# A change to a kernel

A Trainium2 kernel in raw Bass. Each change is traced through the code before it is run; then its result is given, and at the end why.

## The inputs

From the reference program:

~~~python
D_MODEL = 1024
BATCH = 1
SEQ = 1024
DEPTH = 1
MIX_WIDTH = D_MODEL
PLE_DIM = 256
DA_WIDTH = MIX_WIDTH // 2
DA_HEADS = 4
DA_V_DIM = DA_WIDTH // DA_HEADS
DA_HEAD_DIM = DA_V_DIM // 2
ROT_DIM = DA_HEAD_DIM // 4
ROPE_THETA = 500000.0
Q_BLOCK = 128
HG_WIDTH = MIX_WIDTH - DA_WIDTH
HG_HEADS = 4
HG_KEY_DIM = HG_WIDTH // HG_HEADS
HG_VAL_DIM = HG_WIDTH // HG_HEADS
CHUNK = 64
D_FF = 2816
CONV_WIDTH = 3
EPS = 1e-6
IN_SPLIT_SIZES = (
    DA_HEADS * 2 * DA_HEAD_DIM,
    DA_HEADS * 2 * DA_HEAD_DIM,
    DA_HEADS * DA_V_DIM,
    HG_HEADS * HG_KEY_DIM,
    HG_HEADS * HG_KEY_DIM,
    HG_HEADS * HG_KEY_DIM,
    HG_HEADS * HG_VAL_DIM,
    HG_HEADS * HG_VAL_DIM,
)
IN_COLS = sum(IN_SPLIT_SIZES)
IN_SPLIT_POINTS = tuple(int(c) for c in np.cumsum(IN_SPLIT_SIZES)[:-1])
HEAD_DIM = 64
CONV_HEADS = 4
ATTN_HEADS = 8
SGU_HEADS = 4
CONV_W = CONV_HEADS * HEAD_DIM
ATTN_W = ATTN_HEADS * HEAD_DIM
SGU_W = SGU_HEADS * HEAD_DIM
D_MIX = CONV_W + ATTN_W + SGU_W
def setup_inputs(seed=0):
    out = dict(first_inputs(seed))
    for name, value in second_inputs(seed + 1).items():
        if name != "x":
            out[name + "_2"] = value
    return out
def setup_inputs(seed=0):
    import zlib
    import numpy as np
    out = dict(_drawn_inputs(seed))
    spreads = {}
    factors = {'lam_q1': 64.0,
     'hg_lb_gamma': 3.104,
     'ffn_conv_b': 5.149,
     'norm_ple_g': 6.537,
     'q_norm_g_2': 5.144,
     'k_norm_g_2': 7.132,
     'sgu_norm_g_2': 6.376,
     'sgu_b_2': 4.696,
     'norm3_g_2': 36.358}
    for name, (base, spread) in spreads.items():
        noise = np.random.default_rng([zlib.crc32(name.encode()), seed]).standard_normal(out[name].shape)
        drawn = base * np.exp(spread * noise) if base else spread * noise
        out[name] = jnp.asarray(drawn.astype(out[name].dtype))
    for name, factor in factors.items():
        out[name] = (out[name] * factor).astype(out[name].dtype)
    return out
~~~

## The kernel

This version passes the check below. Parts that the changes do not touch are left out, as marked.

~~~python
import itertools
from contextlib import ExitStack
import numpy as np
import concourse.bass as bass
from concourse import mybir
F32 = mybir.dt.float32
F32R = mybir.dt.float32r
I32 = mybir.dt.int32
ALU = mybir.AluOpType
ACT = mybir.ActivationFunctionType
AX_X = mybir.AxisListType.X
P = 128
T = 1024
HALF = 512
KT = 8
FT = 22
# ... lines 17 to 19 left out
HEADS = 4
# ... lines 21 to 72 left out
Q_MIX, Q_FFN, Q_PLE, Q_1, Q_2, Q_3 = range(0, 6 * KT, KT)
H_MIX, H_PLE, H_1, H_3 = range(0, 4 * KT, KT)
E_A22, E_S1, E_S3, E_A11, E_S2, E_A12, E_S4 = range(7)
B_OF = ("T4", "T1", "T3", "B11", "T2", "B21", "B22")
BANK = (0, 1, 2, 3, 4, 3, 4)
BANK_FIRST = (0, 4, 1, 6, 5, 6, 5)
COMB = {"T4": 0, "T1": 1, "T3": 2, "T2": 3}
KORD = (0, 4, 1, 5, 2, 6, 3, 7)
KFIN = (4, 5, 6, 7, 0, 1, 2, 3)
DORD = (E_A22, E_A11, E_S1, E_A12, E_S3, E_S2, E_S4)
SUMS = (E_S1, E_S3, E_S2, E_S4)
HIDDEN = ("T4", "T1", "T3", "T2", "B11", "B21", "B22")
KPAIR = KT // 2
SQ_POOL = (0, 6)
# ... lines 87 to 89 left out
T_ALL = 15
# ... lines 91 to 93 left out
        self.turn, self.n_pairs = turn, n_pairs
# ... lines 95 to 112 left out
        self.before = [max([m for m in range(n) if self.slot[m] == self.slot[n]], default=None)
                       for n in range(self.entries)]
# ... lines 115 to 182 left out
FF1 = Plan(0, FT, (2, 2, 2, 2, 3), None, ((0, (1, 3, 0, 2)), (4, (3, 2, 0, 1)), (19, (1, 2, 0, 3)), (26, (1, 2, 3, 0))))
# ... lines 184 to 235 left out
def bass_two_blocks(nc, io):
    ctx = ExitStack()
    with ctx:
        def at(name, cols, off, dt=F32, parts=P):
            shape = [parts, *cols] if isinstance(cols, tuple) else [parts, cols]
            return nc.alloc_sbuf_tensor_at(name, shape, dt, offset=SBUF_BASE + off)
        def sem(name):
            return ctx.enter_context(nc.semaphore(name))
        KB = 1024
# ... lines 245 to 254 left out
        TMP = 188 * KB
        pad_a = at("pad_a", (2, 1032), TMP)
        sq = at("sq", (2, 1032), TMP)
        c_buf = at("c_buf", T, TMP + 8256)
        ss = at("ss", T, TMP + 8256 + 4096)
# ... lines 260 to 354 left out
        class Operands:
# ... lines 356 to 370 left out
            def block(self, name, j, low):
                if name == "B11":
                    return self.first[j][low][:, :]
                if name in ("B21", "B22"):
                    c = HALF * (name == "B22")
                    return self.lower[j][low][:, c:c + HALF]
                return self.comb[j][low][:, COMB[name], :]
# ... lines 378 to 380 left out
        of1 = Operands("fa", ((0, 8, 32, 36, 40, 42), (120, 24, 64, 44, 84, 86), (48, 104, 16, 92, 20, 22),
                              (56, 96, 76, 68, 72, 74)), (112, 116), ((24, 48), (0, 8), (56, 16)), (-7, 32),
                       ((80, 82, 88, 90), (40, 42, 44, 46)), (84,))
        of2 = Operands("fb", ((0, 8, 16, 20, 24, 26), (28, 36, 44, 48, 52, 54), (56, 96, 72, 76, 64, 66),
                              (104, 120, 80, 84, 68, 70)), (88, 92), ((28, 36), (0, 8), (56, 44)), (-7, 16),
                       ((88, 90, 92, 94),), ())
        def last_sum(q):
# ... lines 388 to 393 stand in the diff
        pad = at("pad", 1032, TMP)
        def entry_square(n):
            return sq[:, 0, 0:T] if n == 2 else of1.square[(0, 1, 0, 0, 1, 0, 1, 0)[n]][:, :]
# ... lines 397 to 400 left out
        ps = ctx.enter_context(nc.psum_tensor("ps", [P, 8, HALF], F32))
        def banks(a, n=2):
            return ps[:, a:a + n, :].rearrange("p a b -> p (a b)")
        gate_row, conv, upper = banks(5), banks(5), ps[:, 7, :]
        x_back = nc.dram_tensor("x_back", (P, KT, T), F32, kind="Internal").ap()
        qk_factors = nc.dram_tensor("qk_factors", (HEADS - 1, 4, 4, T // 4), F32, kind="Internal").ap()
        hidden = [nc.dram_tensor(f"hidden{ff.turn}", (ff.n_mids, P, 7, HALF), F32, kind="Internal").ap()
                  for ff in (FF1, FF2)]
# ... lines 409 to 414 left out
        w_split = sem("w_split")
# ... lines 416 to 422 left out
        sq_ready = sem("sq_ready")
        ss_ready = sem("ss_ready")
# ... lines 425 to 510 left out
        t_stage = sem("t_stage")
        t_hi = sem("t_hi")
        t_lo = sem("t_lo")
# ... lines 514 to 545 left out
        e_out = sem("e_out")
        block = ctx.enter_context(nc.Block())
        @block.sync
        def _(sp_):
# ... lines 550 to 613 left out
            def weights(name, u0, n, cols=(T, T), first=0, skip=0):
                src = io[name]
# ... lines 616 to 658 left out
            def load_down(ff, of, name, m, i):
# ... lines 660 to 681 left out
                src = io[name][2 * m + i % 2, :, i // 2 * HALF:(i // 2 + 1) * HALF]
# ... lines 683 to 690 left out
            def load_block(ff, of, n):
# ... lines 692 to 700 left out
                src = hidden[ff.turn][ms[0]:ms[-1] + 1, :, HIDDEN.index(B_OF[DORD[at_]]), :]
                sp_.dma_start(of.wait_[n % 2][:, 0:len(ms), :], src.rearrange("m p t -> p m t")
                              ).then_inc(block_in[n % 2], 16)
            def load_emb(ff, name, v, h):
# ... lines 705 to 711 left out
                elif h:
                    sp_.wait_ge(e_lo, ff.entry(ff.n_pairs - 1, E_A22) + 1)
                    sp_.wait_ge(s_ready, ff.sum_no["pair", ff.n_pairs - 1, E_S1])
                else:
                    sp_.wait_ge(e_lo, ff.entry(ff.n_pairs - 1, E_S3) + 1)
                sp_.dma_start(quarter[2 + h], io[name][v, :, h * HALF:(h + 1) * HALF]
                              ).then_inc(quarter_in[2 + h], 16)
            def load_p(ff, name, k):
                sp_.wait_ge(f_full, ff.done(ff.n_pairs - 1, E_S1))
# ... lines 721 to 762 left out
            def spread_qk_factors(p):
# ... lines 764 to 767 left out
                for t in range(2):
                    for hh in range(2):
                        src = qk_factors[p - 1, :, 2 * t + hh, :].rearrange("(o r) c -> o r c", o=1)
                        sp_.dma_start(spread_qk[64 * hh:64 * hh + 64, t, :].rearrange("p (r c) -> p r c", r=4),
                                      src.to_broadcast([64, 4, T // 4])).then_inc(qk_fac_in, 16)
# ... lines 773 to 783 left out
        def _(pool):
# ... lines 785 to 826 left out
            def sums_of_squares(q, k):
                pool.wait_ge(sq_ready, q + k + 1)
                if k:
# ... lines 830 to 836 stand in the diff
                    pool.wait_ge(w_hi_done, u + 1)
                    nc.gpsimd.tensor_tensor(w_lo[:, s, 0:cols], w_raw[:, s, 0:cols],
                                            w_hi[:, s, 0:cols].bitcast(F32), ALU.subtract).then_inc(w_split, 1)
                    if ff.turn == 0 and u == u0 + 1:
                        low(ff, ff.entry(0, E_A22), quarter[3])
                    if u0 + 2 <= u < u0 + 2 + SQ_POOL[ff.turn]:
                        sums_of_squares(q, u - u0 - 2)
            def low(ff, e, src):
                r = ff.place(e)
                pool.wait_ge(e_hi_done, e + 1)
                nc.gpsimd.tensor_tensor(ring(w_lo, r), src, ring(w_hi, r).bitcast(F32),
                                        ALU.subtract).then_inc(e_lo, 1)
            def feed_forward(ff, of, u0):
# ... lines 850 to 860 left out
                for q in range(ff.n_pairs):
# ... lines 862 to 866 left out
                    elif ff.turn:
                        pool.wait_ge(e_lo, FF1.down_entry(FF1.groups[-1][0], E_S4) + 1)
# ... lines 869 to 872 left out
                    if q == 0 and ff.turn:
                        pool.wait_ge(t_stage, STAGES + 3)
# ... lines 875 to 880 left out
                    if q == 0:
                        pool.wait_ge(t_stage, STAGES * (ff.turn + 1))
# ... lines 883 to 893 left out
                def down_low(m, i):
                    jj = ff.depth_of[m]
                    src = {E_A22: of.raw[jj][3], E_S3: of.raw[jj][2], E_A11: of.raw[jj][0],
                           E_A12: of.raw[jj][1]}.get(i, of.sums[jj][:, :])
                    low(ff, ff.down_entry(m, i), src)
                def combine(m, i):
                    jj = ff.depth_of[m]
                    total, (q0, q1, q2, q3) = of.sums[jj][:, :], of.raw[jj]
                    if i == E_S1:
# ... lines 903 to 907 left out
                        elif jj == 0:
                            pool.wait_ge(e_lo, ff.entry(ff.n_pairs - 1, E_S4) + 1)
                        tt(total, q2, q3, ALU.add).then_inc(s_ready, 1)
                    elif i == E_S3:
                        loaded(("down", m), 0)
                        pool.wait_ge(s_ready, ff.sum_no["down", m, E_S1])
                        tt(q2, q0, q2, ALU.subtract).then_inc(s_ready, 1)
                    elif i == E_S2:
                        pool.wait_ge(e_lo, ff.down_entry(m, E_S1) + 1)
                        tt(total, total, q0, ALU.subtract).then_inc(s_ready, 1)
                    else:
                        loaded(("down", m), 1)
                        pool.wait_ge(e_lo, ff.down_entry(m, E_S2) + 1)
                        tt(total, total, q1, ALU.subtract).then_inc(s_ready, 1)
# ... lines 922 to 947 left out
        def _(pe):
# ... lines 949 to 966 left out
            def gemm_half(u, hf, s, hi, lo, nk, wait_k=None, first=0, end=None):
# ... lines 968 to 1030 left out
            def row_sums(*sources, first=0, more=False):
                for n, src in enumerate(sources):
                    ends = n + 1 == len(sources)
                    for half, ones in enumerate((lower_rows, upper_rows)):
                        for r in range(4):
                            c = 2 * r + half
                            last = mm(ps[32 * r:32 * r + 32, 7, first:first + P], ones, src[:, c * P:(c + 1) * P],
                                      start=half == 0 and n == 0, stop=half == 1 and ends and not more,
                                      skip_group_check=True)
                if more:
                    for r in range(4):
                        last = mm(ps[32 * r:32 * r + 32, 7, first:first + P], guard[:, 32 * r:32 * r + 32],
                                  ident[:, :], start=False, stop=True, skip_group_check=True)
                last.then_inc(st_sum, 1)
# ... lines 1045 to 1071 left out
            def product(ff, of, q, i):
# ... lines 1073 to 1078 left out
                elif q:
                    if q == 1 and i in (2, 3):
                        pe.wait_ge(rstd_ready, 5 if ff.turn else 2)
# ... lines 1082 to 1087 stand in the diff
                i = DORD[at_]
                n = 7 * g + at_
                ms = ff.groups[g]
                pe.wait_ge(block_lo, ff.block0 + n + 1)
                if n == 0:
                    pe.wait_ge(hid_ready, 22 + 2 * ff.n_pairs if ff.turn else ff.n_pairs)
                elif n == 1:
                    pe.wait_ge(e_out, 2 * KT * ff.turn + KT)
                    pe.wait_ge(f_read, 7 * (ff.pair0 + ff.n_pairs))
# ... lines 1097 to 1114 left out
            def embed(ff, v):
                n = ff.pair0 + ff.n_pairs - 1
                for h in range(2):
                    r = ff.place(ff.emb_entry(v, h))
                    pe.wait_ge(e_lo, ff.emb_entry(v, h) + 1)
                    for t in range(2):
                        for hf in range(2):
                            e = KT * v + 4 * h + 2 * t + hf
                            if e >= 4 and v == 0:
                                pe.wait_ge(e_out, 2 * KT * ff.turn + e - 3)
                            elif v == 0:
                                pe.wait_ge(f_read, 7 * n + (5 if e < 3 else 6))
                            elif e >= KT + 3:
                                pe.wait_ge(e_out, 2 * KT * ff.turn + e - 2)
# ... lines 1129 to 1144 left out
            def feed_forward(ff, of, u_last, n_stat, ss_count):
                t0 = T_ALL * ff.turn
                for first, end in ((0, 2), (2, 3)):
                    for i in range(4):
# ... lines 1149 to 1152 left out
                        for j in range(first, end):
                            pe.wait_ge(t_lo, t0 + T_USED[j])
                            product_step(ff, of, 0, i, j, BANK_FIRST[i], j == 0, False, False)
                for i in LAST:
                    pe.wait_ge(t_lo, t0 + T_LAST[i])
# ... lines 1158 to 1171 stand in the diff
                        product(ff, of, q, i)
                        if q == 1 and i == 0:
# ... lines 1174 to 1180 left out
            for k in range(KT + 2):
# ... lines 1182 to 1188 left out
                if k == KT:
                    pe.wait_ge(param_in, 32)
                    pe.wait_ge(ss_ready, KT)
# ... lines 1192 to 1356 left out
            row_sums(hkd_flat)
# ... lines 1358 to 1367 left out
            for u in range(U_OUTH + 1, U_OUTH + KT):
                for hf in range(2):
                    for k in range(HEADS):
# ... lines 1371 to 1387 stand in the diff
                    gemm_loop(u0, KT, a_hi, a_lo, KT, first=1)
                    return
# ... lines 1390 to 1396 left out
            embedding(N_PLE, Q_PLE, H_PLE, U_PLE, 0)
# ... lines 1398 to 1401 left out
            def second_unit(hf, first, end):
# ... lines 1403 to 1411 left out
            pe.wait_ge(ss_ready, Q_1 + KT)
# ... lines 1413 to 1560 left out
        def _(dve):
            tt = nc.vector.tensor_tensor
            ts = nc.vector.tensor_scalar
            stt = nc.vector.scalar_tensor_tensor
            steps = [0]
            def step(ins):
                ins.then_inc(dve_step, 1)
                steps[0] += 1
                dve.wait_ge(dve_step, steps[0])
# ... lines 1570 to 1651 left out
            def first_sum(k):
                dve.wait_ge(sq_ready, k + 1)
                if k:
                    dve.wait_ge(ss_ready, k)
                tt(ss[:, :], ss[:, :], sq[:, k % 2, 0:T], ALU.add).then_inc(ss_ready, 1)
# ... lines 1657 to 1677 left out
            def row_max(h, qt, m):
# ... lines 1679 to 1683 left out
                ts(rows[:, m, 1:2], rows[:, m, 0:1], -0.125, None, ALU.mult).then_inc(max_ready, 1)
# ... lines 1685 to 1710 left out
            def low(h, t, m):
                dve.wait_ge(qk_high, 4 * h + 2 * (1 - t) + m + 1)
                r, o = slice(64 * m, 64 * m + 64), slice(64 * (1 - m), 64 * (1 - m) + 64)
                hi = (dkk if t else dqs)[h % 2][m][r, :].bitcast(F32)
                ins = tt(dkl[h % 2][r, :] if t else dqs[h % 2][m][o, :], dq[h % 2][r, t, :], hi, ALU.subtract)
                if m:
                    ins.then_inc(qk_low, 1)
# ... lines 1718 to 1728 left out
            for h in range(HEADS):
# ... lines 1730 to 1735 left out
                for qt in range(KT):
# ... lines 1737 to 1748 left out
                    if h + 1 < HEADS:
# ... lines 1750 to 1754 left out
                        elif qt == 4:
                            for part in range(3):
                                rotate(h + 1, 0, part)
                        elif qt == 5:
# ... lines 1759 to 1770 stand in the diff
            def hg_norm(h, bank=None):
                if bank is None:
# ... lines 1773 to 1775 left out
                step(stt(mix[:, HEADS + h, :], mix[:, HEADS + h, :], col("hgn"),
                         spread_g[:, :] if bank is None else banks(bank), ALU.mult, ALU.mult))
# ... lines 1778 to 1792 left out
            for h in range(HEADS):
# ... lines 1794 to 1804 left out
                def decay_pairs(l):
                    src, first = decays(l)
# ... lines 1807 to 1852 left out
                def decay(l, g):
                    hs, n = 1 << l, HALF >> (l + 1)
                    src, first = decays(l)
# ... lines 1856 to 1924 left out
            def add_to_x(u, k, old=None, bank=0):
                for hf in range(2):
                    c = slice(hf * HALF, (hf + 1) * HALF)
# ... lines 1928 to 1946 stand in the diff
                step(stt(t1, a[:, 0:HALF], gk, t3, ALU.mult, ALU.subtract))
                step(stt(t2, b[:, HALF:T], g4, t1, ALU.mult, ALU.add))
                step(stt(t3, b[:, HALF:T], g4, t3, ALU.mult, ALU.subtract))
                stt(t4, b[:, 0:HALF], g4, t2, ALU.mult, ALU.subtract).then_inc(t_stage, 1)
            def lows(of, which, jj, gain):
                k = jj
                t0 = T_ALL * which + 3 * jj
# ... lines 1954 to 1960 stand in the diff
                dve.wait_ge(t_hi, t0 + 1)
                stt(of.first[jj][1][:, :], x[:, k, 0:HALF], col(gain, k), of.first[jj][0][:, :].bitcast(F32),
                    ALU.mult, ALU.subtract).then_inc(t_lo, 1)
                if jj == KPAIR - 1:
                    for name, high in (("T3", 5), ("T4", 6), ("T2", 6)):
                        one(name, high)
# ... lines 1967 to 1972 stand in the diff
            def lower_low(of, which, jj, gain):
                k4 = jj + KPAIR
# ... lines 1975 to 1994 stand in the diff
                    tt(total, squares[0], squares[1], ALU.add).then_inc(ss_ready, 2)
                else:
                    dve.wait_ge(ss_ready, q + n)
                    tt(ss[:, :] if n == KT - 1 else total, total, squares[n % 2], ALU.add).then_inc(ss_ready, 1)
            def out_projection(u0, turn, of, gain):
                def scaled(k):
                    dve.wait_ge(x_in[k], 16 * turn)
                    step(stt(x[:, k, :], x[:, k, :], col("final", k), rstd[:, :], ALU.mult, ALU.mult))
                nc.vector.memset(ss[:, :], 0.0).then_inc(ss_zero, 1)
                dve.wait_ge(xf_ready, 2)
                scaled(KORD[0])
                for n in range(KT):
                    add_to_x(u0 + n, KORD[n], bank=2 if n in (1, KT - 1) else 0)
                    if n < 5:
                        scaled(KORD[n + 1])
                    elif n == 5:
                        scaled(KORD[6])
                        scaled(KORD[7])
                    dve.wait_ge(acc_free, half_no(u0 + n, 1))
                    if n in (2, 4):
                        lows(of, 1, n // 2 - 1, gain)
                    elif n in (1, 3):
                        staged(of, n // 2, gain)
                    elif n == 5:
                        dve.wait_ge(b_free, 1)
                        staged(of, 2, gain)
                        lows(of, 1, 2, gain)
                staged(of, 3, gain)
# ... lines 2023 to 2029 stand in the diff
                    n = ff.added(g, at_, c)
                    row, hf = {E_S1: (c + KPAIR, 1), E_A12: (c, 0), E_S4: (c, 1)}.get(i, (c + KPAIR, 0))
# ... lines 2032 to 2040 left out
            def block_low(ff, of, n):
                g = n // 7
                if g < len(ff.groups):
                    d = len(ff.groups[g])
                    hi, lo = of.ring[n % 3]
                    dve.wait_ge(block_hi, ff.block0 + n + 1)
                    tt(lo[:, 0:d, :], of.wait_[n % 2][:, 0:d, :], hi[:, 0:d, :].bitcast(F32),
                       ALU.subtract).then_inc(block_lo, 1)
            x11, x12 = x[:, 0:KPAIR, 0:HALF], x[:, 0:KPAIR, HALF:T]
            x21, x22 = x[:, KPAIR:KT, 0:HALF], x[:, KPAIR:KT, HALF:T]
# ... lines 2051 to 2053 left out
            def downs(ff, of, h, gain):
                def low(k):
                    dve.wait_ge(h_hi, h + KFIN.index(k) + 1)
                    stt(a_lo[:, k, :], x[:, k, :], col(gain, k), a_hi[:, k, :].bitcast(F32), ALU.mult,
                        ALU.subtract).then_inc(h_lo, 1)
                def add_up(n):
                    add_square((Q_PLE, Q_3)[ff.turn], n, banks((5, 2)[ff.turn]), [sq[:, r, 0:T] for r in range(2)])
                for g in range(len(ff.groups)):
                    for at_ in range(7):
                        if g + 1 == len(ff.groups) and at_ == 6:
                            for j in range(2):
                                r = slice(2 * j, 2 * j + 2)
                                dve.wait_ge(x_add, ff.added(g, 5, 2 * j + 1))
# ... lines 2067 to 2072 left out
                        block_low(ff, of, 7 * g + at_ + 3)
                low(4)
                low(5)
                dve.wait_ge(x_add, ff.add_end)
                add_up(1)
                low(6)
# ... lines 2079 to 2083 left out
                for n in range(KPAIR + 1, KT):
                    add_up(n)
            def hidden_sums(m):
                b11, b12, b21, b22 = (hbuf[:, n // 2, n % 2 * HALF:(n % 2 + 1) * HALF] for n in range(4))
                t4, t1, t3, t2 = (hcomb[:, n, :] for n in range(4))
                if m:
                    dve.wait_ge(hid_out, 48 * m)
                step(tt(t1, b11, b12, ALU.subtract))
                step(tt(t2, b22, t1, ALU.add))
                step(tt(t3, b22, b12, ALU.subtract))
                tt(t4, b21, t2, ALU.subtract).then_inc(hid_comb, 1)
            def lower_row(ff, q, between, first, second):
                n = 7 * (ff.pair0 + q)
                bk = BANK if q else BANK_FIRST
                dve.wait_ge(p1_out, ff.pair0 + q + 1)
# ... lines 2099 to 2105 stand in the diff
                tt(first, ps[:, bk[E_A22], :], between, ALU.add).then_inc(f_read, 1)
                tt(second, between, ps[:, bk[E_S1], :], ALU.subtract).then_inc(f_read, 1)
                tt(uv[:, 1, :], uv[:, 0, :], ps[:, bk[E_S1], :], ALU.subtract).then_inc(f_read, 1)
                dve.wait_ge(f_read, n + 5)
            for n in range(KT):
                k = KORD[n]
                dve.wait_ge(acc_free, half_no(U_OUT + n, 1))
# ... lines 2113 to 2125 stand in the diff
            def gated_tile(q):
                n = 7 * q
                bk = BANK if q else BANK_FIRST
                gate = pad[:, 1:T + 1]
                left, right = pad[:, 1:HALF + 1], pad[:, HALF + 1:T + 1]
                if q == 0:
                    lower_row(FF1, q, right, left, right)
# ... lines 2133 to 2135 left out
                else:
                    lower_row(FF1, q, right, gate_row[:, 0:HALF], gate_row[:, HALF:T])
                    if q + 1 == FF1.n_pairs:
                        block_low(FF1, of1, 0)
                    tt(gate, gate_row, rstd[:, :], ALU.mult).then_inc(gated, 1)
                dve.wait_ge(f_full, FF1.done(q, E_A12))
                tt(uv[:, 0, :], ps[:, bk[E_A12], :], rstd[:, 0:HALF], ALU.mult).then_inc(f_read, 1)
                dve.wait_ge(f_full, FF1.done(q, E_S4))
# ... lines 2144 to 2151 left out
                step(stt(conv, gate, col("conv_w1", q), conv, ALU.mult, ALU.add))
                stt(conv, pad[:, 2:T + 2], col("conv_w2", q), conv, ALU.mult, ALU.add).then_inc(conv_done, 1)
                if q in (2, 4, 6, 8):
                    differences(slice(q // 2 - 1, q // 2))
                dve.wait_ge(act_done, q + 1)
# ... lines 2157 to 2168 stand in the diff
            def final_low(k):
                dve.wait_ge(h_hi, H_1 + k + 1)
                stt(a_lo[:, k, :], x[:, k, :], dcol("fin_n1", k), a_hi[:, k, :].bitcast(F32), ALU.mult,
                    ALU.subtract).then_inc(h_lo, 1)
            def add_squares(k):
                dve.wait_ge(sq_ready, Q_1 + k + 1)
                tt(fss[:, :, :], fss[:, :, :], (fsq, fsq2)[k == KT - 2][:, :, :], ALU.add).then_inc(ss_ready, 1)
                dve.wait_ge(ss_ready, Q_1 + k + 1)
            def embedding(u0, turn, rs):
# ... lines 2178 to 2180 left out
                dve.wait_ge(ss_ready, Q_PLE + KT if turn == 0 else Q_3 + KT)
                dve.wait_ge(e_out, 2 * KT * (turn + 1))
# ... lines 2183 to 2209 left out
            ts(fin, ps[:, 7, 0:P], 1.0 / T, EPS, ALU.mult, ALU.add).then_inc(st_var, 1)
# ... lines 2211 to 2215 left out
            ts(both, both, EPS, None, ALU.add).then_inc(st_var, 1)
# ... lines 2217 to 2252 left out
            for t, gain in enumerate((dcol("qn"), col("kn"))):
                stt(sk[0][:, t, :], sk[0][:, t, :], gain, banks(4 - 2 * t), ALU.mult, ALU.mult).then_inc(qk2_ready, 1)
# ... lines 2255 to 2363 left out
        def _(act):
            def av(out, in_, f, **kw):
                return nc.scalar.activation(out, in_, f, **kw)
            steps = [0]
            def step(ins):
                ins.then_inc(act_step, 1)
                steps[0] += 1
                act.wait_ge(act_step, steps[0])
# ... lines 2372 to 2495 left out
            def mix_high(k, hi):
                act.wait_ge(mix_ready, max(k + 1, HEADS))
                av(hi[:, :], mix[:, k, :], ACT.Copy).then_inc(f_hi, 1)
            def weights_high(u):
                act.wait_ge(w_in[u % 2], 16 * (u // 2 + 1))
                act.wait_ge(acc_full, half_no(u - 2, 1))
                av(w_hi[:, u % 2, :], w_raw[:, u % 2, :], ACT.Copy).then_inc(w_hi_done, 1)
            for h in range(HEADS):
# ... lines 2504 to 2514 left out
                av(hvt[:, :, :], banks(2).rearrange("p (c e) -> p c e", c=KT), ACT.Copy).then_inc(v_ready, 1)
                if h + 1 < HEADS:
                    weights_high(u + 5)
                for l in range(LEVELS):
                    for g in range(2):
# ... lines 2520 to 2524 left out
                        av(hkd_flat[:, g * HALF:(g + 1) * HALF].rearrange("p (n h t) -> p n h t", h=2, t=hs),
                           halves(hk, l, g * HALF, HALF), ACT.Copy).then_inc(k_joined, 1)
# ... lines 2527 to 2531 left out
                for d in range(2):
# ... lines 2533 to 2535 left out
                    av(hkd[:, :, :], banks(2).rearrange("p (c e) -> p c e", c=KT),
                       ACT.Copy).then_inc(kdt_ready, 1)
# ... lines 2538 to 2547 left out
                av(mix[:, HEADS + h, :], banks(6), ACT.Copy).then_inc(ho_out, 1)
# ... lines 2549 to 2551 left out
            def rounded(first, last, m):
                act.wait_ge(mix_ready, m)
                for k in range(first, last):
                    av(b_hi[:, k, :], mix[:, k, :], ACT.Copy).then_inc(f_hi, 1)
# ... lines 2556 to 2559 left out
            def square_of(q, n, u):
                act.wait_ge(acc_free, half_no(u, 1))
                if n >= 2:
                    act.wait_ge(ss_ready, q + n - 1)
                av(sq[:, n % 2, 0:T], x[:, KORD[n], :], ACT.Square).then_inc(sq_ready, 1)
            def late_square(turn, n):
                q = (Q_FFN, Q_2)[turn]
                if turn:
                    out = late_sq[turn][n % 2][:, :]
                    if n >= SQ_POOL[turn] + 2:
                        act.wait_ge(ss_ready, q + n - 1)
                else:
                    out = entry_square(n)
                    if n > 2:
                        act.wait_ge(ss_ready, q + (2, 2, 4, 5, 8)[n - 3])
                av(out, x[:, KORD[n], :], ACT.Square).then_inc(sq_ready, 1)
            def highs(of, jj, gain):
                av(of.first[jj][0][:, :], x[:, jj, 0:HALF], ACT.Copy, scale=col(gain, jj)).then_inc(t_hi, 1)
                av(of.lower[jj][0][:, :], x[:, jj + KPAIR, :], ACT.Copy, scale=col(gain, jj + KPAIR)).then_inc(t_hi, 1)
            def output_weights_high(u, cols):
# ... lines 2580 to 2582 left out
                av(w_hi[:, u % 2, 0:cols], w_raw[:, u % 2, 0:cols], ACT.Copy).then_inc(w_hi_done, 1)
            def combined_high(of, which, jj):
                act.wait_ge(t_stage, STAGES * which + jj + 1)
                if jj < KPAIR - 1:
                    av(of.comb[jj][0][:, :, :], of.stage[jj][:, :, :], ACT.Copy).then_inc(t_hi, 1)
                    return
# ... lines 2589 to 2595 stand in the diff
            def leave_embedding(turn, e):
                k, hf = e // 2, e % 2
                act.wait_ge(e_mm, 2 * KT * turn + e + 1)
                av(emb[k][:, hf * HALF:(hf + 1) * HALF], ps[:, (FF1, FF2)[turn].emb_bank(e), :], ACT.Copy).then_inc(e_out, 1)
            def entry_high(ff, of, e):
# ... lines 2601 to 2605 left out
                if before is not None:
# ... lines 2607 to 2611 left out
                if what == "emb":
                    act.wait_ge(quarter_in[2 + i], 16 * ff.load_no[kind])
                    src = quarter[2 + i]
                else:
                    jj = ff.depth_of[q] if what == "down" else 0
                    part = {E_A11: 0, E_A12: 1, E_A22: 3}.get(i)
                    if part is not None:
                        act.wait_ge(quarter_in[part] if jj == 0 else raw_in[jj - 1][part],
                                    16 * ff.load_no[what, q, part])
                        src = of.raw[jj][part]
                    else:
                        act.wait_ge(s_ready, ff.sum_no[kind])
                        src = of.raw[jj][2] if i == E_S3 else of.sums[jj][:, :]
                        if what == "pair" and i == E_S4:
                            src = last_sum(q)
                av(ring(w_hi, ff.place(e)), src, ACT.Copy).then_inc(e_hi_done, 1)
            def copy_first(ff, q):
                act.wait_ge(f_full, ff.done(q, E_A11))
                if q == 0:
                    act.wait_ge(ss_ready, (Q_2 if ff.turn else Q_FFN) + SQ_POOL[ff.turn])
# ... lines 2632 to 2638 left out
                av(first_copy(q), ps[:, bk[E_A11], :], ACT.Copy).then_inc(p1_out, 1)
# ... lines 2640 to 2645 left out
            def tile_square(q, k):
                act.wait_ge(hid_ready, FF1.n_pairs + 2 * q + k + 1)
# ... lines 2648 to 2650 left out
            def squares(q):
                tile_square(q, 0)
                tile_square(q, 1)
            def block_high(ff, of, n):
# ... lines 2655 to 2658 left out
                if n == 0:
                    act.wait_ge(f_full, ff.done(ff.n_pairs - 1, E_S3))
                elif n < 3:
                    act.wait_ge(f_full, ff.done(ff.n_pairs - 1, E_S4))
# ... lines 2663 to 2666 left out
                av(of.ring[n % 3][0][:, 0:d, :], of.wait_[n % 2][:, 0:d, :], ACT.Copy).then_inc(block_hi, 1)
            def feed_forward(ff, of, n_stat, first_part, second_part):
                last = ff.n_pairs - 1
                for q in range(ff.n_pairs):
                    for i in range(7):
# ... lines 2672 to 2678 left out
                            copy_first(ff, q)
                        if q == last and i in (E_S2, E_A12):
                            round_embedding(ff.turn, i - E_S2)
# ... lines 2682 to 2688 stand in the diff
                        if q == 0 and ff.turn == 0 and i == E_S1:
                            late_square(ff.turn, 1)
                        if q == 0 and i == E_S4:
# ... lines 2692 to 2716 left out
            def ends(ff, q, gain, u0):
                def high(k):
# ... lines 2719 to 2722 left out
                    av(a_hi[:, k, :], x[:, k, :], ACT.Copy, scale=col(gain, k)).then_inc(h_hi, 1)
                def square(n):
                    if n > 1:
                        act.wait_ge(ss_ready, q + n - 1)
                    av(sq[:, n % 2, 0:T], x[:, KFIN[n], :], ACT.Square).then_inc(sq_ready, 1)
# ... lines 2728 to 2734 left out
                av(w_hi[:, 0, :], w_raw[:, 0, :], ACT.Copy).then_inc(w_hi_done, 1)
# ... lines 2736 to 2753 left out
                av(w_hi[:, 1, :], w_raw[:, 1, :], ACT.Copy).then_inc(w_hi_done, 1)
# ... lines 2755 to 2778 left out
            def final_high(k):
                if k < KT - 1:
                    act.wait_ge(a_free, k + 1)
                av(a_hi[:, k, :], x[:, k, :], ACT.Copy, scale=dcol("fin_n1", k)).then_inc(h_hi, 1)
            def embedding(u0, turn, n):
                row_sqrt(n)
                keep_rstd(n)
                for k in range(KT):
# ... lines 2787 to 2798 left out
                    else:
                        if k == KT - 1:
                            final_high(KT - 1)
                            act.wait_ge(ss_ready, Q_1 + KT - 2)
                        to = fsq2 if k == KT - 2 else fsq
                        av(to[:, 0, :], x[:, k, :], ACT.Square)
                        av(to[:, 1, :], x[:, k, :], ACT.Square, scale=col("final", k)).then_inc(sq_ready, 1)
# ... lines 2806 to 2842 left out
            def square(p, t):
# ... lines 2844 to 2956 left out
def kernel(**inputs):
# ... lines 2958 to 3017 left out
    io = {k: nc.dram_tensor(f"in_{k}", a.shape, mybir.dt.from_np(a.dtype), kind="ExternalInput").ap()
          for k, a in arrays.items()}
    io["out"] = nc.dram_tensor("out_x", (P, KT, T), F32, kind="ExternalOutput").ap()
# ... lines 3021 to 3024 left out
~~~

## The check

Each version is built for the chip and then run in the instruction-level simulator with its race detector on. The run must end, and the outputs must be finite and agree with the reference within bounds. A version can fail by a data race, a semaphore race, a deadlock, NaN or inf, wrong values, a read of memory that it has not written, or a refusal by the build. The simulator fills memory that was never written with NaN and refuses most reads of bytes that still belong to an earlier tile.

## Change 1, to the kernel above

~~~diff
--- before.py
+++ after.py
@@ -388,6 +388,11 @@
             return asum[:, :] if q else chunk[:, :]
         def first_copy(q):
             return chunk[:, :] if q == 1 else uv[:, 0, :]
+        early = at("early", (2, HALF), -15 * KB)
+        def last_first(of):
+            if of is of1:
+                return early[:, 0, :], early[:, 1, :]
+            return of.stage[KPAIR - 1][:, COMB["T4"], :], of.stage[KPAIR - 1][:, COMB["T1"], :]
         hbuf = at("hbuf", (2, T), -15 * KB)
         hcomb = at("hcomb", (4, HALF), 112 * KB)
         late_sq = [of1.square, of2.square]
@@ -830,7 +835,7 @@
                     pool.wait_ge(ss_ready, q + k)
                 else:
                     pool.wait_ge(ss_zero, 1)
-                nc.gpsimd.tensor_tensor(ss[:, :], ss[:, :], sq[:, k % 2, 0:T], ALU.add).then_inc(ss_ready, 1)
+                nc.gpsimd.tensor_tensor(ss[:, :], ss[:, :], sq[:, k % 2, 0:T], ALU.add).then_inc(ss_ready, 1 if k < 5 else 3)
             def lows_and_sums(ff, u0, cols, q):
                 for u in range(u0, u0 + KT):
                     s = u % 2
@@ -1082,6 +1087,8 @@
                     pe.wait_ge(f_read, 7 * (n - 1) + (3, 5, 5, 6, 7)[i])
                 bank = (BANK if q else BANK_FIRST)[i]
                 for j in range(KPAIR):
+                    if q == 0 and i == 5 and j > 1:
+                        pe.wait_ge(t_lo, T_ALL * ff.turn + T_ALL - KPAIR + 1 + j)
                     product_step(ff, of, q, i, j, bank, j == 0 and i != 5, j == KPAIR - 1 and i != 3,
                                  j == KPAIR - 1)
             def downward(ff, of, g, at_):
@@ -1158,14 +1165,13 @@
                     product_step(ff, of, 0, i, KPAIR - 1, BANK_FIRST[i], False, i != E_A11, True)
                 pe.wait_ge(t_lo, t0 + T_LAST[E_A22] + 1)
                 product(ff, of, 0, 4)
-                pe.wait_ge(t_lo, t0 + T_ALL)
                 product(ff, of, 0, 5)
                 product(ff, of, 0, 6)
                 pe.wait_ge(ss_ready, ss_count)
+                pe.wait_ge(sq_ready, ss_count)
                 if ff.turn:
-                    row_sums(ss)
+                    row_sums(ss, of2.square[0], of2.square[1])
                 else:
-                    pe.wait_ge(sq_ready, ss_count)
                     row_sums(ss, entry_square(KT - 2), entry_square(KT - 1))
                 for q in range(1, ff.n_pairs):
                     for i in range(7):
@@ -1371,17 +1377,19 @@
                         gated_half(u, hf, k)
             feed_forward(FF1, of1, U_OUTH + KT - 1, N_FFN, Q_FFN + KT)
             def embedding(n, q0, h0, u0, turn):
-                pe.wait_ge(e_out, 2 * KT * turn + KT + 6)
+                if not turn:
+                    pe.wait_ge(e_out, KT + 6)
                 for at_, k in enumerate(KFIN):
                     pe.wait_ge(h_lo, h0 + at_ + 1)
                     for hf in range(2):
                         k_step(u0, hf, k, 0, a_hi, a_lo, KT, at_=at_)
                 pe.wait_ge(e_out, 2 * KT * (turn + 1))
-                pe.wait_ge(ss_ready, q0 + KT)
-                row_sums(ss)
                 for hf in range(2):
                     for k in range(KT):
-                        if hf == 0 and k == 6:
+                        if hf == 0 and k == 3:
+                            pe.wait_ge(ss_ready, q0 + KT)
+                            row_sums(ss)
+                        if hf == 1 and k == 1:
                             row_bcast(n, 5)
                         k_step(u0 + 1, hf, k, 1, a_hi, a_lo, KT, 2 + hf)
                 if turn:
@@ -1759,12 +1767,12 @@
                             low(h + 1, 1, 0)
                         elif qt == 6:
                             low(h + 1, 1, 1)
-                        elif qt == 7:
-                            low(h + 1, 0, 0)
-                            low(h + 1, 0, 1)
                 combine(h, KT - 1)
                 da_guard(h)
                 evict(sum(slots[3 * KT - 3:3 * KT], []), u_next, next_)
+                if h + 1 < HEADS:
+                    low(h + 1, 0, 0)
+                    low(h + 1, 0, 1)
                 evict(sum(slots[3 * KT:], []), u_next, next_)
             def chunks(buf, size):
                 return buf.rearrange("p (n t) -> p n t", t=size)
@@ -1928,19 +1936,23 @@
                     dve.wait_ge(acc_full, half_no(u, hf))
                     tt(x[:, k, c], ps[:, bank + hf, :], x[:, k, c] if old is None else old[:, c],
                        ALU.add).then_inc(acc_free, 1)
-            def staged(of, jj, gain):
+            def staged(of, jj, gain, part=0):
                 k, k4 = jj, jj + KPAIR
                 gk, g4 = col(gain, k), col(gain, k4)
                 a, b = x[:, k, :], x[:, k4, :]
                 t1, t2, t3, t4 = (of.stage[jj][:, COMB[t], :] for t in ("T1", "T2", "T3", "T4"))
                 if jj == KPAIR - 1:
+                    scaled, t1 = last_first(of)
                     t0 = STAGES * (of is of2) + jj
-                    step(ts(t3, a[:, HALF:T], gk, None, ALU.mult))
-                    stt(t1, a[:, 0:HALF], gk, t3, ALU.mult, ALU.subtract).then_inc(t_stage, 1)
+                    if part < 2:
+                        step(ts(scaled, a[:, HALF:T], gk, None, ALU.mult))
+                        stt(t1, a[:, 0:HALF], gk, scaled, ALU.mult, ALU.subtract).then_inc(t_stage, 1)
+                    if part == 1:
+                        return
                     dve.wait_ge(t_stage, t0 + 1)
                     stt(t2, b[:, HALF:T], g4, t1, ALU.mult, ALU.add).then_inc(t_stage, 1)
-                    stt(t3, b[:, HALF:T], g4, t3, ALU.mult, ALU.subtract).then_inc(t_stage, 1)
-                    dve.wait_ge(t_stage, t0 + 2)
+                    stt(t3, b[:, HALF:T], g4, scaled, ALU.mult, ALU.subtract).then_inc(t_stage, 1)
+                    dve.wait_ge(t_stage, t0 + 3)
                     stt(t4, b[:, 0:HALF], g4, t2, ALU.mult, ALU.subtract).then_inc(t_stage, 1)
                     return
                 step(ts(t3, a[:, HALF:T], gk, None, ALU.mult))
@@ -1954,7 +1966,8 @@
                 def one(name, high):
                     c = COMB[name]
                     dve.wait_ge(t_hi, t0 + high)
-                    tt(of.comb[jj][1][:, c, :], of.stage[jj][:, c, :], of.comb[jj][0][:, c, :].bitcast(F32),
+                    src = last_first(of)[1] if name == "T1" else of.stage[jj][:, c, :]
+                    tt(of.comb[jj][1][:, c, :], src, of.comb[jj][0][:, c, :].bitcast(F32),
                        ALU.subtract).then_inc(t_lo, 1)
                 if jj == KPAIR - 1:
                     one("T1", 4)
@@ -1967,6 +1980,8 @@
                     return
                 if jj < 2:
                     lower_low(of, which, jj, gain)
+                elif which == 0:
+                    staged(of, KPAIR - 1, gain, 1)
                 dve.wait_ge(t_hi, t0 + 3)
                 tt(of.comb[jj][1][:, :, :], of.stage[jj][:, :, :], of.comb[jj][0][:, :, :].bitcast(F32),
                    ALU.subtract).then_inc(t_lo, 1)
@@ -1975,20 +1990,15 @@
                 dve.wait_ge(t_hi, T_ALL * which + 3 * jj + 2)
                 stt(of.lower[jj][1][:, :], x[:, k4, :], col(gain, k4), of.lower[jj][0][:, :].bitcast(F32),
                     ALU.mult, ALU.subtract).then_inc(t_lo, 1)
-            def late_sums(turn, q, first, end):
+            def late_sums(q, first, end):
                 for n in range(first, end):
-                    if turn:
-                        dve.wait_ge(sq_ready, q + n + 1)
+                    dve.wait_ge(sq_ready, q + n + 1)
+                    if n == 1:
+                        tt(banks(2), entry_square(0), entry_square(1), ALU.add).then_inc(ss_ready, 2)
+                    else:
                         dve.wait_ge(ss_ready, q + n)
-                        tt(ss[:, :], ss[:, :], late_sq[turn][n % 2][:, :], ALU.add).then_inc(ss_ready, 1)
-                    else:
-                        dve.wait_ge(sq_ready, q + n + 1)
-                        if n == 1:
-                            tt(banks(2), entry_square(0), entry_square(1), ALU.add).then_inc(ss_ready, 2)
-                        else:
-                            dve.wait_ge(ss_ready, q + n)
-                            tt(ss[:, :] if n == 5 else banks(2), banks(2), entry_square(n),
-                               ALU.add).then_inc(ss_ready, 3 if n == 5 else 1)
+                        tt(ss[:, :] if n == 5 else banks(2), banks(2), entry_square(n),
+                           ALU.add).then_inc(ss_ready, 3 if n == 5 else 1)
             def add_square(q, n, total, squares):
                 dve.wait_ge(sq_ready, q + n + 1)
                 if n == 1:
@@ -2023,7 +2033,6 @@
                 lows(of, 1, 3, gain)
                 for jj in (2, 3):
                     lower_low(of, 1, jj, gain)
-                late_sums(1, Q_2, SQ_POOL[1], KT)
             def add_down(ff, g, at_):
                 i = DORD[at_]
                 for c in range(4):
@@ -2099,7 +2108,7 @@
                 dve.wait_ge(f_full, ff.done(q, E_S2))
                 tt(uv[:, 0, :], ps[:, bk[E_S2], :], first_copy(q), ALU.add).then_inc(f_read, 1)
                 if ff.turn == 0 and q == 0:
-                    late_sums(0, Q_FFN, 3, KT - 2)
+                    late_sums(Q_FFN, 3, KT - 2)
                 dve.wait_ge(f_read, n + 1)
                 tt(between, ps[:, bk[E_S3], :], uv[:, 0, :], ALU.add).then_inc(f_read, 1)
                 dve.wait_ge(f_read, n + 2)
@@ -2113,13 +2122,13 @@
                 add_to_x(U_OUTH + n, k, xpart[n], 2 * (n % 2))
                 dve.wait_ge(acc_free, half_no(U_OUTH + n, 1))
                 if n % 2:
-                    staged(of1, n // 2, "norm_ffn")
+                    staged(of1, n // 2, "norm_ffn", 2 if n == KT - 1 else 0)
                 elif n:
                     lows(of1, 0, n // 2 - 1, "norm_ffn")
             lows(of1, 0, KPAIR - 1, "norm_ffn")
             for jj in (2, 3):
                 lower_low(of1, 0, jj, "norm_ffn")
-            late_sums(0, Q_FFN, 1, 3)
+            late_sums(Q_FFN, 1, 3)
             dve.wait_ge(ss_ready, Q_FFN + 3)
             for at_ in (0, T + 1):
                 step(nc.vector.memset(pad[:, at_:at_ + 1], 0.0))
@@ -2157,12 +2166,13 @@
                 if q > 1:
                     dve.wait_ge(hid_out, 48 * (q // 2))
                 tt(hbuf[:, q % 2, :], conv, uv_row, ALU.mult).then_inc(hid_ready, 1)
+                if q + 1 == FF1.n_pairs:
+                    block_low(FF1, of1, 1)
                 dve.wait_ge(hid_ready, q + 1)
                 if q % 2:
                     hidden_sums(q // 2)
             for q in range(FF1.n_pairs):
                 gated_tile(q)
-            block_low(FF1, of1, 1)
             block_low(FF1, of1, 2)
             downs(FF1, of1, H_PLE, "norm_ple")
             row_inverse(N_PLE, 1.0 / T)
@@ -2589,7 +2599,8 @@
                 for n, name in enumerate(("T1", "T2", "T3", "T4")):
                     c = COMB[name]
                     act.wait_ge(t_stage, STAGES * which + jj + n + 1)
-                    av(of.comb[jj][0][:, c, :], of.stage[jj][:, c, :], ACT.Copy).then_inc(t_hi, 1)
+                    src = last_first(of)[1] if name == "T1" else of.stage[jj][:, c, :]
+                    av(of.comb[jj][0][:, c, :], src, ACT.Copy).then_inc(t_hi, 1)
             def round_embedding(turn, k):
                 act.wait_ge(p_in[k], 16 * (turn + 1))
                 av(e_hi[:, k, :], p_raw[k][:, :], ACT.Copy).then_inc(p_hi, 1)
@@ -2682,7 +2693,7 @@
                         if q == last and i == E_A12:
                             block_high(ff, of, 0)
                         if q == 0 and ff.turn == 0:
-                            for n in ((), (), (2, 3), (4, 5), (6, 7), (), ())[i]:
+                            for n in ((), (), (2,), (3, 4, 5), (6, 7), (), ())[i]:
                                 late_square(ff.turn, n)
                         if q < last or i < E_A12:
                             entry_high(ff, of, ff.entry(q, i) + 4)
~~~

### Trace

1. Hunks in order:
- `early` at -15 KB, 2 x 2 KB, over `hbuf`'s first tile; `last_first` picks the jj=3 scratch and T1.
- Pool's `sums_of_squares`: the last increment of `ss_ready` becomes 3.
- `product`: `t_lo` waits inside i=5; the full `t_lo` wait before it goes.
- `row_sums` in turn 1 takes `ss` and both `of2.square`; the `sq_ready` wait applies to both turns.
- PE `embedding`: the `e_out` KT+6 wait is kept for turn 0 only; `ss_ready` and `row_sums` move after three steps of unit u0+1; `row_bcast` moves to hf 1, k 1.
- DVE attention: the `low(h + 1, 0, *)` pair moves after the first `evict`.
- `staged` gains parts, called from `lows(jj=2)` in turn 0; `one` and ACT's highs read T1 through `last_first`.
- `late_sums` loses its turn-1 form and call.
- `block_low(FF1, of1, 1)` moves into the last `gated_tile`.
- ACT's square 3 moves from i=2 to i=3.

2. `early`. The bytes are [-15, -11) KB; `hbuf[:,0,:]` covers the same. DVE writes `scaled` and T1 during the mix out-projection. ACT reads T1 and increments `t_hi`; DVE's `one("T1", 4)` waits for that `t_hi`. The first `hbuf` write comes later on DVE, in `gated_tile(0)`, so ACT's read is ordered before it. What else occupies -15 KB earlier stands in left-out lines.

3. Staged parts. At n=6, `lows(of1, 0, 2)` calls part 1, which needs x[:,3,:]. KORD[6]=3, and the `acc_free` wait for that unit has just passed. At n=7 part 2 needs x[:,7,:], and KORD[7]=7. The order of `t_stage` stays T1, T2, T3, T4, which matches ACT's `jj + n + 1`. In turn 1 `scaled` is T4's slot. Could T4 be overwritten while T3 still reads it? The wait is now `t0 + 3`, after T3. Closed.

4. Turn-1 sums. SQ_POOL[1]=6, so Pool adds k=0..5, with increments 1,1,1,1,1,3, making 8 in all. ACT's `copy_first` waits Q_2+6, met only by the last add. Squares 6 and 7 go to `late_sq[1][0]` and `[1]`, with no reuse, and PE waits on both `ss_ready` and `sq_ready`. The value ss + sq6 + sq7 is the full sum. DVE no longer waits for Pool's reads of `sq`; is `sq` overwritten early? In turn 1 `lower_row` waits `p1_out`, which follows `copy_first`'s `ss_ready` wait. That covers its use of the TMP bytes.

5. `t_lo`. Increments per turn: jj=0 gives 3, jj=1 reaches 6, jj=2 reaches 8, jj=3 gives first, T1, T3, T4, T2 and reaches 13, then lower 2 is 14 and lower 3 is 15. Product 5 reads B21, that is `lower[j]`. The new waits are 15-4+1+j: 14 at j=2, 15 at j=3. `lower[0]` and `lower[1]` were done by 6, below an earlier wait. Product 6 follows in order. Closed.

6. PE `embedding`. Which banks does unit u0+1 write? The call is `k_step(u0 + 1, hf, k, 1, a_hi, a_lo, KT, 2 + hf)`. Its signature is left out, but unit u0 passes no such argument and the evictions use `bank=2` against 0, so the last argument reads as the bank: 2 for hf=0, 3 for hf=1.

7. Who else holds banks 2 and 3 then? `add_up(n)` calls `add_square((Q_PLE, Q_3)[ff.turn], n, banks((5, 2)[ff.turn]), ...)`. In turn 0 the running total of squares is in banks 5 and 6; in turn 1 it is in banks 2 and 3. In `add_square` n=1 writes the total, the middle trips read and write it, and n=7 reads it while writing `ss`. So in turn 1 DVE uses banks 2 and 3 until its increment to Q_3+8 = 48.

8. Before the change PE ran `pe.wait_ge(ss_ready, q0 + KT)` ahead of every u0+1 step, so bank 2 was free. Now at hf=0 the steps k=0,1,2 write bank 2 before that wait, which stands at k==3. Does another wait order them?
- `h_lo` up to h0+8: in `downs` the tail loop `for n in range(KPAIR + 1, KT): add_up(n)` holds only adds, and the function ends there; all lows precede it. So h_lo full leaves add_up(5), (6) and (7) outstanding.
- `e_out` 32: incremented by ACT's `leave_embedding`. ACT's `square(7)` waits `ss_ready` q+6 only, so no printed ACT line waits for add_up(7).
- Weights of unit u0+1: the printed lines on their path (ACT rounding, Pool low) name `w_in`, `w_hi_done`, not this `ss_ready` value. Lines inside `k_step` are left out, but the original explicit wait is the only printed order.

9. Turn 0 under the same move: total in banks 5 and 6, u0+1 in 2 and 3, `row_bcast(n, 5)` after `ss_ready`. Turn 0 is clean. In turn 1 PE's first matmul into bank 2 overwrites the total that add_up(5..7) still read and write. The Trainium skill's PSUM page says a TensorE write and a VectorE access to one bank and quadrant together raise a collision and must be semaphore-guarded by bank.

10. The dropped turn-1 `e_out` wait: unit u0 uses banks 0 and 1; `emb_bank` is left out, and turn 1's total being moved from 5 to 2 suggests that embeddings there sit in the upper banks. No fault is shown.

11. The rest. The moved attention lows stay on DVE in order, with their own `qk_high` waits. `block_low(1)` waits `block_hi` 2, whose printed ACT wait is the last pair's E_S4, already consumed by then. Square 3 at i=3 waits `ss_ready` Q_FFN+2, given by `late_sums(Q_FFN, 1, 3)`. These close.

12. The deciding place is turn 1's embedding: PE writing bank 2 unordered with DVE's running total there. The race detector should report this before any value is compared. The residual doubt is the unprinted `k_step` signature. The forecast is a data race.

Verdict before the run: it fails with a data race (chance of passing: 17 in 100).

### Result

The version failed with a data race.

~~~text
PsumBankConflict: PSUM bank conflict (core 0): PE WRITE(ps) and the earlier DVE WRITE(ps) both use PSUM bank 2, partitions 0-31, and nothing orders them: the earlier instruction is DVE instruction #2287 and engine PE is only synchronized with DVE instructions through #2286.
Prior Instruction I-23952 : DVE TensorTensor wait:S[ss_ready]>=45 out=[dt.float32@ps_set+1024:[[4096, 128], [1, 1024]]] in=[dt.float32@ps_set+1024:[[4096, 128], [1, 1024]], dt.float32@sq_60_set+1032:[[2064, 128], [1, 1024]]] op=AluOpType.add  update:S[ss_ready]++1
Current Instruction I-18330 :  PE Matmult wait:S[w_split]>=88 out=[dt.float32@ps_set+1024:[[4096, 128], [1, 512]]] in=[dt.float32r@a_hi_49_set:[[8192, 128], [1, 512]], dt.float32r@w_hi_56_set+1024:[[2048, 128], [1, 128]]] start_tensor_calc=True stop_tensor_calc=False tile_size=(128, 128) tile_position=(0, 0) 
~~~

## Why change 1 failed

Another version passed the same check. Against the failing version:

~~~diff
--- before.py
+++ after.py
@@ -1386,10 +1386,14 @@
                 pe.wait_ge(e_out, 2 * KT * (turn + 1))
                 for hf in range(2):
                     for k in range(KT):
-                        if hf == 0 and k == 3:
+                        if hf == 0 and k == (0 if turn else 3):
                             pe.wait_ge(ss_ready, q0 + KT)
-                            row_sums(ss)
-                        if hf == 1 and k == 1:
+                            if turn:
+                                pe.wait_ge(sq_ready, q0 + KT)
+                                row_sums(ss, sq[:, 0, 0:T], sq[:, 1, 0:T])
+                            else:
+                                row_sums(ss)
+                        if (hf, k) == ((0, 6) if turn else (1, 1)):
                             row_bcast(n, 5)
                         k_step(u0 + 1, hf, k, 1, a_hi, a_lo, KT, 2 + hf)
                 if turn:
@@ -1999,13 +2003,14 @@
                         dve.wait_ge(ss_ready, q + n)
                         tt(ss[:, :] if n == 5 else banks(2), banks(2), entry_square(n),
                            ALU.add).then_inc(ss_ready, 3 if n == 5 else 1)
-            def add_square(q, n, total, squares):
+            def add_square(q, n, total, squares, last):
                 dve.wait_ge(sq_ready, q + n + 1)
                 if n == 1:
                     tt(total, squares[0], squares[1], ALU.add).then_inc(ss_ready, 2)
                 else:
                     dve.wait_ge(ss_ready, q + n)
-                    tt(ss[:, :] if n == KT - 1 else total, total, squares[n % 2], ALU.add).then_inc(ss_ready, 1)
+                    tt(ss[:, :] if n == last else total, total, squares[n % 2],
+                       ALU.add).then_inc(ss_ready, KT - n if n == last else 1)
             def out_projection(u0, turn, of, gain):
                 def scaled(k):
                     dve.wait_ge(x_in[k], 16 * turn)
@@ -2066,7 +2071,9 @@
                     stt(a_lo[:, k, :], x[:, k, :], col(gain, k), a_hi[:, k, :].bitcast(F32), ALU.mult,
                         ALU.subtract).then_inc(h_lo, 1)
                 def add_up(n):
-                    add_square((Q_PLE, Q_3)[ff.turn], n, banks((5, 2)[ff.turn]), [sq[:, r, 0:T] for r in range(2)])
+                    if ff.turn == 0 or n < KT - 2:
+                        add_square((Q_PLE, Q_3)[ff.turn], n, banks((5, 2)[ff.turn]), [sq[:, r, 0:T] for r in range(2)],
+                                   KT - 3 if ff.turn else KT - 1)
                 for g in range(len(ff.groups)):
                     for at_ in range(7):
                         if g + 1 == len(ff.groups) and at_ == 6:
~~~

The message names add_up(5) of turn 1. `wait:S[ss_ready]>=45` is `q + n` with Q_3 = 40 and n = 5, and the input at `+1032` is `sq` row 1, as an odd n selects. That add writes the running total in `banks((5, 2)[ff.turn])`, so banks 2 and 3. The PE matmul is the first step of unit u0+1 with hf = 0: it has `start_tensor_calc=True` and writes 512 columns of bank 2.

Before the change, `pe.wait_ge(ss_ready, q0 + KT)` (48) stood ahead of the hf loop of unit u0+1 and kept PE off bank 2. The change put it behind `if hf == 0 and k == 3`, so the steps k = 0, 1, 2 run first. PE then knows DVE only through #2286, while the add is #2287.

In the repair, `k == (0 if turn else 3)` restores the wait before the first bank 2 write of turn 1. The other two hunks make n = 5 the last add: it writes `ss` and adds 3, so 2+1+1+1+3 = 8 still gives 48. `row_sums` takes squares 6 and 7 from `sq` after `sq_ready`. This is a cure by real ordering.

The deciding rule is the message's, and the PSUM page of the Trainium skill agrees. There, a TensorE write and a VectorE access to one bank and quadrant at once raise PSUM_COLLISION and spoil data, so on a chip the result can be spoiled too (not run).

The trace in hindsight. The forecast was right. Step 8 decided it, together with step 7: the k = 0 to 2 matmuls enter bank 2 ahead of the moved wait while add_up(5) to (7) may be outstanding. The message names add_up(5) and the first matmul.

Step 5 is false at "jj=3 gives first, T1": `one("T1", 4)` stands before the `first` subtraction, so T1 is increment 9 and `first` is 10; the totals 13, 14 and 15 hold.

Step 9 is false at "add_up(5..7) still read and write": add_up(7) only reads the total and writes `ss`.

Step 6 guessed the bank argument from the call, since the signature is left out; the message confirms bank 2. Step 10 rested on the unprinted `emb_bank`; the passing version still drops that `e_out` wait.

To carry over. When a semaphore wait is moved later inside a matmul loop, list each PSUM bank that the steps now ahead of it write, in every turn of a shared helper, and look for another engine's running total that only that wait kept apart.
